# A change to a kernel

A Trainium2 kernel in Tile for eight cores. Each change is traced through the code before it is run; then its result is given, and at the end why.

## The inputs

From the reference program:

~~~python
D_MODEL = 1024
BATCH = 1
SEQ = 256
DEPTH = 2
EPS = 1e-6
MIX_DIM = D_MODEL
CONV_DIM = MIX_DIM // 2
CONV_GROUPS = 8
CONV_K = 3
LSTM_HEADS = 4
LSTM_DIM = MIX_DIM - CONV_DIM
LSTM_DH = LSTM_DIM // LSTM_HEADS
CHUNK = 128
OFF_XIN = 0
OFF_B = OFF_XIN + CONV_DIM
OFF_C = OFF_B + CONV_DIM
OFF_Q = OFF_C + CONV_DIM
OFF_K = OFF_Q + LSTM_DIM
OFF_V = OFF_K + LSTM_DIM
OFF_O = OFF_V + LSTM_DIM
OFF_IF = OFF_O + LSTM_DIM
IN_COLS = OFF_IF + 2 * LSTM_HEADS
N_MEM = 256
X_HEADS = 4
X_DH = D_MODEL // X_HEADS
P_HEADS = 8
N_KEYS = 128
N_EXPERTS = N_KEYS * N_KEYS
P_QDIM = 256
P_HALF = P_QDIM // 2
TOPK = 16
PEER_BLOCK = 128
kernel_name = 'hybrid_conv_mlstm_peer_block'
_drawn_inputs = setup_float32
def setup_float32(seed: int = 0) -> dict:
    key = jax.random.key(0)
    ks = jax.random.split(key, 24)
    def nrm(k, shape, scale):
        return jax.random.normal(k, shape, jnp.float32) * scale
    x = nrm(ks[0], (BATCH, SEQ, D_MODEL), 1.0)
    mem = nrm(ks[1], (BATCH, N_MEM, D_MODEL), 1.0)
    g_mix = 1.0 + nrm(ks[2], (DEPTH, D_MODEL), 0.02)
    w_in = nrm(ks[3], (DEPTH, D_MODEL, IN_COLS), D_MODEL ** -0.5)
    b_i = nrm(ks[4], (DEPTH, LSTM_HEADS), 0.1)
    b_f = 3.0 + nrm(ks[5], (DEPTH, LSTM_HEADS), 0.1)
    b_if = jnp.concatenate([b_i, b_f], axis=-1)
    conv_w = nrm(ks[6], (DEPTH, CONV_K, CONV_DIM), CONV_K ** -0.5)
    conv_b = nrm(ks[7], (DEPTH, CONV_DIM), 0.02)
    g_head = 1.0 + nrm(ks[8], (DEPTH, LSTM_DIM), 0.02)
    w_out = nrm(ks[9], (DEPTH, MIX_DIM, D_MODEL), MIX_DIM ** -0.5)
    g_xattn = 1.0 + nrm(ks[10], (DEPTH, D_MODEL), 0.02)
    g_mem = 1.0 + nrm(ks[11], (DEPTH, D_MODEL), 0.02)
    w_xq = nrm(ks[12], (DEPTH, D_MODEL, D_MODEL), D_MODEL ** -0.5)
    w_xk = nrm(ks[13], (DEPTH, D_MODEL, D_MODEL), D_MODEL ** -0.5)
    w_xv = nrm(ks[14], (DEPTH, D_MODEL, D_MODEL), D_MODEL ** -0.5)
    w_xo = nrm(ks[15], (DEPTH, D_MODEL, D_MODEL), D_MODEL ** -0.5)
    g_ffn = 1.0 + nrm(ks[16], (DEPTH, D_MODEL), 0.02)
    w_pq = nrm(ks[17], (DEPTH, D_MODEL, P_HEADS * P_QDIM), D_MODEL ** -0.5)
    sub_keys = nrm(ks[18], (DEPTH, P_HEADS, 2, N_KEYS, P_HALF), P_HALF ** -0.5)
    u_experts = nrm(ks[19], (DEPTH, N_EXPERTS, D_MODEL), D_MODEL ** -0.5)
    v_experts = nrm(ks[20], (DEPTH, N_EXPERTS, D_MODEL), 0.25)
    g_final = 1.0 + nrm(ks[21], (D_MODEL,), 0.02)
    return {'x': x, 'mem': mem, 'g_mix': g_mix, 'w_in': w_in, 'b_if': b_if, 'conv_w': conv_w,
            'conv_b': conv_b, 'g_head': g_head, 'w_out': w_out, 'g_xattn': g_xattn, 'g_mem': g_mem,
            'w_xq': w_xq, 'w_xk': w_xk, 'w_xv': w_xv, 'w_xo': w_xo, 'g_ffn': g_ffn, 'w_pq': w_pq,
            'sub_keys': sub_keys, 'u_experts': u_experts, 'v_experts': v_experts, 'g_final': g_final}
def setup_float32(seed=0):
    import zlib
    import numpy as np
    out = dict(_drawn_inputs(seed))
    spreads = {}
    factors = {'g_xattn': 7.31, 'g_mem': 5.779, 'g_final': 7.542, 'g_ffn': 3.146}
    for name, (base, spread) in spreads.items():
        noise = np.random.default_rng([zlib.crc32(name.encode()), seed]).standard_normal(out[name].shape)
        drawn = base * np.exp(spread * noise) if base else spread * noise
        out[name] = __import__('jax').numpy.asarray(drawn.astype(out[name].dtype))
    for name, factor in factors.items():
        out[name] = (out[name] * factor).astype(out[name].dtype)
    return out
def setup_inputs():
    return {k: jnp.asarray(v).astype(jnp.bfloat16) for k, v in setup_float32(0).items()}
~~~

## The kernel

This version passes the check below. Parts that the changes do not touch are left out, as marked.

~~~python
import concourse.bass as bass
import concourse.tile as tile
from concourse import mybir
ALL = ("core_a", "core_b", "hbm")
PAIR = ("core_a", "core_b")
BF = mybir.dt.bfloat16
F32 = mybir.dt.float32
HF = mybir.dt.float16
U32 = mybir.dt.uint32
I32 = mybir.dt.int32
OP = mybir.AluOpType
AF = mybir.ActivationFunctionType
# ... lines 13 to 15 left out
T = 256
BLOCKS = [(0, 0, 1, 16), (16, 1, 1, 8), (24, 2, 2, 5), (34, 4, 4, 3), (46, 8, 8, 1)]
def input_shard_spec():
    return {
# ... lines 20 to 32 left out
        "w_pq": (None, None, ALL),
        "sub_keys": (None, ALL, None, None, None),
        "u_experts": (None, ALL, None),
        "v_experts": (None, ALL, None),
    }
def kernel(tc, ins, outs):
    nc = tc.nc
    out = outs[0]
    V, S, P, PE, SP = nc.vector, nc.scalar, nc.gpsimd, nc.tensor, nc.sync
# ... lines 42 to 48 stand in the diff
        tc.psum_pool(name="psum", bufs=4) as pp,
        tc.psum_pool(name="ptr", bufs=1) as pt,
        tc.psum_pool(name="pfill", bufs=3) as pfl,
    ):
        def ps(nm="ps"):
            return pp.tile([128, 512], F32, name=nm, tag="ps")
        def psf(nm="psf"):
            return pfl.tile([128, 512], F32, name=nm, tag="fill")
        def ptilef(nm="trf"):
            return pfl.tile([128, 1024], BF, name=nm, tag="fill")
        fillers = []
        def fill(ns):
            while ns > 0 and fillers:
                try:
                    ns -= next(fillers[0])
                except StopIteration:
                    fillers.pop(0)
            if ns > 0:
                warm(ns)
        def finish(gen):
            while gen in fillers:
# ... lines 70 to 76 stand in the diff
            d = SP.dma_start(out=out, in_=in_)
            if len(bulk) >= 3:
                tc.add_manual_dep(d.ins, bulk[-3].ins.name, mybir.DependencyInfo(mybir.DependencyClass.Sync, mybir.DependencyReason.DATA), reason="load pacing")
            bulk.append(d)
            return d
        def ptile(nm="tr", dt=BF):
            return pt.tile([128, 1024], dt, name=nm, tag="tr")
        pid = SP.partition_id()
        head = pid // 2
        pid_pe = PE.partition_id()
# ... lines 87 to 102 stand in the diff
            t = pool.tile([128, 8, n], BF, name=nm, tag=tag or nm)
            step = 8 if n < 256 else 4
            for k in range(0, 8, step):
                load(t[:, k : k + step, :], src[k * 128 : k * 128 + step * 128, :].rearrange("(k p) n -> p k n", p=128))
# ... lines 107 to 144 stand in the diff
        V.memset(ident[:], 0.0)
        P.affine_select(out=ident[:], in_=ident[:], compare_op=OP.not_equal, fill=1.0, base=0, pattern=[[-1, 128]], channel_multiplier=1)
        ident16 = cp.tile([128, 128], HF, name="ident16")
        V.tensor_copy(ident16[:], ident[:])
        identf = cp.tile([128, 128], F32, name="identf")
        V.tensor_copy(identf[:], ident[:])
        onesf = cp.tile([128, 128], F32, name="onesf")
        V.memset(onesf[:], 1.0)
        tri = cp.tile([128, 128], F32, name="tri")
        P.affine_select(out=tri[:], in_=onesf[:], compare_op=OP.is_ge, fill=0.0, base=0, pattern=[[1, 128]], channel_multiplier=-1)
        cmask = cp.tile([128, 128], BF, name="cmask")
        V.memset(cmask[:], 0.0)
        P.affine_select(out=cmask[:], in_=cmask[:], compare_op=OP.is_ge, fill=-1e30, base=0, pattern=[[1, 128]], channel_multiplier=-1)
        ones_bf = cp.tile([128, 128], BF, name="ones_bf")
        V.memset(ones_bf[:], 1.0)
        wide = cp.tile([128, 512], BF, name="wide")
        V.memset(wide[:], 1.0)
        iota_i = cp.tile([128, 256], I32, name="iota_i")
# ... lines 163 to 168 stand in the diff
        code = cp.tile([128, 54], U32, name="code")
# ... lines 170 to 186 stand in the diff
            with tc.collective(replica_groups=GROUPS, shared_outs=[i[0] for i in items], sems=len(items), stream=turn[0] % 4) as cc:
                incs = [cc.remote_dma_broadcast_einops(dst, src, remote_sem=sem, **{kind: pat}) for sem, (dst, src, kind, pat) in zip(cc.sems, items)]
                for sem, inc, item in zip(cc.sems, incs, items):
                    cc.wait_inc(sem, inc, acquire=[item[0]])
        epsc = cp.tile([128, 1], F32, name="epsc")
        V.memset(epsc[:], EPS)
        def rsqrt(dst, src, scale):
            S.activation(dst, src, AF.Ln, bias=epsc[:], scale=scale)
            S.activation(dst, dst, AF.Exp, scale=-0.5)
        def norm_gather(xT, gcol, nm, lo=False):
            xg = sp.tile([128, T], HF, name="xg")
            V.tensor_scalar(xg[:], xT, gcol, None, OP.mult)
            xgT = ap.tile([128, 8, T], HF, name=f"xgT_{nm}", tag="xgT", bufs=2)
            items = [(xgT[:], xg[:], "repeat", "R p f -> S p R f")]
            parts = [xgT]
            if lo:
                xl = sp.tile([128, T], HF, name="xl")
                V.scalar_tensor_tensor(xl[:], xT, gcol, xg[:], OP.mult, OP.subtract)
                xlT = ap.tile([128, 8, T], HF, name=f"xlT_{nm}", tag="xgT", bufs=2)
                items.append((xlT[:], xl[:], "repeat", "R p f -> S p R f"))
                parts.append(xlT)
            item, part = sumsq(xT)
            items.append(item)
            broadcast(*items)
            return parts, part
        def sumsq(xT):
# ... lines 213 to 219 left out
            part = sp.tile([8, 2, T], BF, name="sspart")
            return (part[:].rearrange("p h t -> p (h t)"), row[:].rearrange("p h t -> p (h t)"), "repeat", "R p f -> S (R p) f"), part
        def rstd_of(part, bc=True, halves=(0, 1), ro=0):
# ... lines 223 to 235 left out
        def proj(dst, w, lo, n, parts):
            for h, xp in enumerate(parts):
                for k in range(8):
                    PE.matmul(dst, lhsT=w[:, k, lo : lo + n], rhs=xp[:, k, :], start=(h == 0 and k == 0), stop=(h == len(parts) - 1 and k == 7))
        def proj_t(dst, w, lo, n, parts, a):
            for h, xp in enumerate(parts):
# ... lines 242 to 258 stand in the diff
                    trm = ptilef("trm")
                    for k in range(8):
                        PE.transpose(trm[:, k * 128 : k * 128 + 128], mem_sb[:, a, k * 128 : k * 128 + 128], ident[:])
                    V.tensor_copy(memT[:, :, a * 128 : a * 128 + 128], trm[:].rearrange("p (k t) -> p k t", k=8))
                    yield 430
                pm = psf("pm")
                for a in range(2):
                    V.tensor_scalar(rdiag[:, a, :], identf[:], rsm[:, a : a + 1], None, OP.mult)
                    PE.matmul(pm[:, a * 128 : a * 128 + 128], lhsT=onesf[:], rhs=rdiag[:, a, :], start=True, stop=True)
                V.tensor_copy(rsmb[:], pm[:, 0:256])
                yield 430
            mg = stg.tile([128, 8, T], HF, name="mg")
            ml = stg.tile([128, 8, T], HF, name="ml")
            def scale(k):
# ... lines 273 to 285 stand in the diff
            proj(pv[:, 0:256], w["wv"], 0, 128, [mg])
            yield 860
            vT = stg.tile([128, T], HF, name="vT")
            V.tensor_tensor(vT[:], pv[:, 0:256], rsmb[:], OP.mult)
            vTa = stg.tile([128, 8, T], HF, name="vTa")
            broadcast((vTa[:], vT[:], "repeat", "R p f -> S p R f"))
            kT = stg.tile([128, 2, 2, T], HF, name="kT")
            pk = psf("pk")
            kf = stg.tile([128, 2, T], F32, name="kf", tag="wT")
            for b in range(2):
                proj(pk[:, b * T : b * T + T], w["wk"], b * 128, 128, [mg, ml])
                yield 1710
# ... lines 298 to 304 stand in the diff
                    k = 2 * k2 + kk
                    for n, (b, h) in enumerate([(0, 0), (0, 1), (1, 0), (1, 1)]):
                        PE.matmul(pq[:, kk * T : kk * T + T], lhsT=wqT[:, b, k, :], rhs=kT[:, h, b, :], start=(n == 0), stop=(n == 3))
                pq2 = pq[:].rearrange("p (k m) -> p k m", k=2)
                S.copy(qk[:, 0, 2 * k2 : 2 * k2 + 2, :], pq2)
# ... lines 310 to 316 stand in the diff
                    for mb in range(2):
                        o = (2 * h + mb) * 128
                        for q in range(2):
                            r = 2 * (2 * hh + h) + q
                            PE.matmul(pvo[:, o : o + 128], lhsT=vTa[:, r, mb * 128 : mb * 128 + 128], rhs=w["wxo"][:, r, :], start=(q == 0), stop=(q == 1))
                S.copy(vo[:, 2 * hh : 2 * hh + 2].rearrange("p h b d -> p (h b d)"), pvo[:])
                yield 430
            dst["vo"] = vo
            kyT = stg.tile([128, 2, 128], BF, name="kyT")
            trk = ptilef("trk")
# ... lines 327 to 333 stand in the diff
                for k in range(8):
                    PE.transpose(trw[:, k * 128 : k * 128 + 128], w["wpq"][:, k, p * 128 : p * 128 + 128], ident[:])
                V.tensor_copy(wT[:], trw[:])
                yield 430
                for h in range(2):
                    pw = psf("pw")
                    for k in range(4):
                        kk = 4 * h + k
                        PE.matmul(pw[:, k * 128 : k * 128 + 128], lhsT=wT[:, kk * 128 : kk * 128 + 128], rhs=kyT[:, p, :], start=True, stop=True)
# ... lines 343 to 353 stand in the diff
                yield 430
                for h in range(2):
                    dst = uT[:, 4 * h : 4 * h + 4, i * 128 : i * 128 + 128]
                    src = tru[:, 512 * h : 512 * h + 512].rearrange("p (k e) -> p k e", k=4)
                    if h == 0:
# ... lines 359 to 370 stand in the diff
                proj_t(pv[:, a * 256 : a * 256 + 130], w, 448, 130, xgT, a)
            rstd, rcol = rstd_of(part)
            gt = sp.tile([128, 2, 2], F32, name="gt")
# ... lines 374 to 388 stand in the diff
            qT = sp.tile([128, T], HF, name="qT")
            V.scalar_tensor_tensor(qT[:], pqk[:, 0:256], 128.0 ** -0.5, rstd, OP.mult, OP.mult)
            kT = sp.tile([128, T], HF, name="kTm")
            V.tensor_tensor(kT[:], pqk[:, 256:512], rstd, OP.mult)
            vv = sp.tile([128, 2, 128], HF, name="vv")
            for a in range(2):
                V.tensor_scalar(vv[:, a, :], pv[:, a * 256 : a * 256 + 128], rcol[:, a : a + 1], None, OP.mult)
            pr = ps("prow")
# ... lines 397 to 405 left out
            V.tensor_tensor(crow[:], pr[0:1, 0:256], nb[:], OP.add)
# ... lines 407 to 411 left out
            V.tensor_scalar(nmrow[:], mrow[:], -1.0, None, OP.mult)
# ... lines 413 to 431 stand in the diff
            pd = ps("pd")
# ... lines 433 to 439 stand in the diff
            PE.matmul(pd[:, 256:384], lhsT=ident[:], rhs=cmask[:], start=False, stop=True)
            dw = sp.tile([128, 384], F32, name="dw")
            S.activation(dw[:, 0:256], pd[:, 0:256], AF.Exp, bias=ccol[:, 0:1])
            S.activation(dw[:, 256:384], pd[:, 256:384], AF.Exp, bias=ccol[:, 1:2])
            pe_ = ps("pen")
            PE.matmul(pe_[:, 0:256], lhsT=onesf[0:1, :], rhs=erow[:], start=True, stop=True)
# ... lines 446 to 466 stand in the diff
            V.scalar_tensor_tensor(dd[:], zo[:], 1.0, dd[:], OP.add, OP.mult)
            S.activation(dd[:], dd[:], AF.Ln)
            S.activation(dd[:], dd[:], AF.Exp, scale=-1.0)
            hl = sp.tile([128, T], F32, name="hl", tag="en")
# ... lines 471 to 479 stand in the diff
            V.scalar_tensor_tensor(yl[:], hl[:], cols[:, 7 + l : 8 + l], hr[:], OP.mult, OP.mult)
# ... lines 481 to 483 left out
            fill(2600)
            pf = ps("pf")
            wo = mid[l]["wo"]
            woc = mid[l]["woc"]
# ... lines 488 to 491 left out
            xn = sp.tile([128, T], F32, name="xT", bufs=2)
# ... lines 493 to 503 stand in the diff
            for n, (xp, h) in enumerate(terms):
                for k in range(8):
                    PE.matmul(pss[:, 0:256], lhsT=xp[:, k, half], rhs=qk[:, h, k, :], start=(n == 0 and k == 0), stop=(n == 2 and k == 7))
            _, rc = rstd_of(part, bc=False, halves=(half,))
            r16 = sp.tile([128, 1], F32, name="r16")
            V.tensor_scalar(r16[:], rc, 1.0 / 16, None, OP.mult)
            mx = sp.tile([128, 1], F32, name="mx")
            V.reduce_max(mx[:], pss[:, 0:256], axis=AX.X)
            V.scalar_tensor_tensor(mx[:], mx[:], -1.0, r16[:], OP.mult, OP.mult)
            pr = sp.tile([128, 256], F32, name="pr", tag="dw")
            z = sp.tile([128, 1], F32, name="z")
            S.activation(pr[:], pss[:, 0:256], AF.Exp, bias=mx[:], scale=r16[:], accum_out=z[:])
# ... lines 516 to 522 stand in the diff
            pT = sp.tile([128, 2, 128], HF, name="pT", tag="yl")
# ... lines 524 to 532 stand in the diff
                    PE.matmul(pf[:, 0:256], lhsT=vo[:, h, b, :], rhs=pTa[:, 2 * h : 2 * h + 2, b, :], start=(h == 0 and b == 0), stop=(h == 3 and b == 1))
# ... lines 534 to 540 stand in the diff
            sv = gp.tile([128, 2, 16], F32, name="sv", bufs=2)
            for h in range(2):
                V.max(sv[:, h, 0:8], sc[:, 2 * a + h, :])
                yield
            for h in range(2):
                V.match_replace(sc2[:, h, :], sv[:, h, 0:8], sc[:, 2 * a + h, :], -3e38)
                yield
# ... lines 548 to 562 left out
            wv = gp.tile([128, 16], F32, name="wv", bufs=2)
# ... lines 564 to 585 left out
            for h in range(2):
                V.tensor_tensor(e[:, h], iota_bf[:, None, 0:16].broadcast_to([128, 16, 16]), rk[:, h, :, None].broadcast_to([128, 16, 16]), OP.is_equal)
                yield
            V.reciprocal(gz[:], gz[:])
            yield
            r48 = gp.tile([128, 3, 16], HF, name="r48", bufs=2)
            V.tensor_scalar(r48[:, 2, :], ge[:], gz[:], None, OP.mult)
            yield
            V.tensor_tensor(e[:], e[:], si[:, :, None, :].broadcast_to([128, 2, 16, 16]), OP.mult)
            yield
# ... lines 596 to 602 stand in the diff
            rT = gp.tile([16, 3, 128], HF, name="rT", bufs=2)
            V.tensor_copy(rT[:], trr[0:16, 0:384].rearrange("p (q t) -> p q t", q=3))
# ... lines 605 to 611 stand in the diff
            V.tensor_tensor(at[:], iota8[:], q[:, 0].broadcast_to([128, 128, 8]), OP.is_equal)
            V.tensor_tensor(bt[:], iota8[:], q[:, 1].broadcast_to([128, 128, 8]), OP.is_equal)
            V.tensor_tensor(at[:], at[:], q[:, 2].broadcast_to([128, 128, 8]), OP.mult)
            return at, bt
        def gates(gs, ab, c):
            at, bt = ab
            for t4 in range(2):
                pg = ps("pg")
                for tt in range(4):
                    t = 4 * t4 + tt
# ... lines 622 to 634 stand in the diff
                pk = ps("psc")
                for k in range(8):
                    PE.matmul(pk[:, 0:256], lhsT=xgT[:, k, a * 128 : a * 128 + 128], rhs=wr[:, k, :], start=(k == 0), stop=(k == 7))
                pks.append(pk)
            rstd, rcol = rstd_of(part)
            while fillers:
                fill(100)
            hT = gp.tile([128, 8, T], HF, name="hT", tag="gr", bufs=2)
# ... lines 643 to 647 left out
            def act_mm(i2):
# ... lines 649 to 655 left out
                if i2 < RAW:
                    an = gp.tile([128, 2, T], F32, name="an", tag="at", bufs=2)
                    S.copy(an[:].rearrange("p b t -> p (b t)"), pa[:])
                    P.tensor_tensor(an[:], an[:], rstd[:, None, :].broadcast_to([128, 2, T]), OP.mult)
                    pas[i2] = an[:].rearrange("p b t -> p (b t)")
            def gelu(i2):
                S.activation(wa[:, 2 * i2 : 2 * i2 + 2, :].rearrange("p i t -> p (i t)"), pas[i2], AF.Gelu)
# ... lines 663 to 670 stand in the diff
            live = [g0, g1]
            while live[0] is g0:
                for g in list(live):
                    if next(g, 1) == 1:
# ... lines 675 to 708 stand in the diff
            S.preload_act_table_set(LNEXP)
            warm(1500)
            ods = []
            for a in range(2):
                for i4 in range(4):
                    wi = wa[:, 4 * i4 : 4 * i4 + 4, a * 128 : a * 128 + 128].rearrange("p i (r t) -> p i r t", r=8)
                    V.tensor_tensor(wi, wi, grs[a][:, :, 4 * i4 : 4 * i4 + 4, :].rearrange("p r i t -> p i r t"), OP.mult)
# ... lines 716 to 734 left out
            xn = sp.tile([128, T], F32, name="xT", bufs=2)
            V.tensor_tensor(xn[:], pz[:, 0:256], xT, OP.add)
            return xn[:]
        def load_woc(l):
            t = wp.tile([64, 8, 128], BF, name=f"woc{l}", tag="woc")
            load(t[:], ins["w_out"][l, 0:512, :].rearrange("(k p) n -> p k n", p=64))
            return t
        def load_out(l):
            return dict(wo=load_wo(l), woc=load_woc(l))
        def until(dst, key):
            while key not in dst:
# ... lines 746 to 786 stand in the diff
        fo = sp.tile([128, 256], HF, name="fo", tag="yl")
        V.tensor_copy(fo[:], trf[:, 0:256])
        fa = ap.tile([128, 8, 256], HF, name="fa", tag="gat", bufs=2)
        item, part = sumsq(xT)
        broadcast(item, (fa[:], fo[:], "repeat", "R p f -> S p R f"))
        _, rcol = rstd_of(part, bc=False)
        yo = ap.tile([128, 2, 8, 128], BF, name="yo", tag="xgT", bufs=2)
# ... lines 794 to 796 left out
~~~

## The check

Each version is built for the chip and then run in the instruction-level simulator with its race detector on. The run must end, and the outputs must be finite and agree with the reference within bounds. A version can fail by a data race, a semaphore race, a deadlock, NaN or inf, wrong values, a read of memory that it has not written, or a refusal by the build. The simulator fills memory that was never written with NaN and refuses most reads of bytes that still belong to an earlier tile. Tile gives a tile its slot at its first write; tiles of one tag take their slots in the order in which the code first writes them, while other ready work may be reordered; a deadlock over slots is found when the kernel is built. The race detector takes semaphore waits and drains, with what follows from them, as order. Queue order serves between TensorE's matmuls and transposes, except in the row-tile case below; on another engine it does not order a compute instruction's write after an earlier compute instruction's read, whatever the distance. It also counts as data races, when nothing orders them, two engines on one PSUM bank and 32-partition quadrant, reads included; two matmuls from different row tiles of one tiling mode into one bank and quadrant; and two Pool instructions in which different Q7 cores both read or both write the same 16 partitions, the cores being counted from each operand's start partition. A wait on an engine's compute instruction covers its earlier compute instructions. Most reads of SBUF or PSUM bytes last written under another tensor's name are refused, padding included.

## Change 1, to the kernel above

~~~diff
--- before.py
+++ after.py
@@ -42,7 +42,7 @@
     with (
         tc.sbuf_pool(name="const", bufs=1) as cp,
         tc.sbuf_pool(name="wts", bufs=1) as wp,
-        tc.sbuf_pool(name="ustage", bufs=3) as usp,
+        tc.sbuf_pool(name="ustage", bufs=5) as usp,
         tc.sbuf_pool(name="experts", bufs=1) as ep,
         tc.sbuf_pool(name="act", bufs=1) as ap,
         tc.sbuf_pool(name="small", bufs=1) as sp,
@@ -70,7 +70,7 @@
                 fill(100)
         def warm(ns):
             pw = psf("warm")
-            for _ in range(max(1, int(ns) // 213)):
+            for _ in range(max(1, int(ns) // 480)):
                 PE.matmul(pw[:], lhsT=ones_bf[:], rhs=wide[:], start=True, stop=True)
         bulk = []
         def load(out, in_):
@@ -87,16 +87,19 @@
         par = pid_pe % 2
         x_sb = cp.tile([128, 2, 128], BF, name="x_sb")
         S.dma_start(out=x_sb[:], in_=ins["x"][0].rearrange("(a p) d -> p a d", p=128))
+        gvec = cp.tile([32, 128], BF, name="gvec")
+        V.memset(gvec[:], 0.0)
+        S.dma_start(out=gvec[0:2, :], in_=ins["g_mix"][:, :])
+        S.dma_start(out=gvec[2:4, :], in_=ins["g_xattn"][:, :])
+        S.dma_start(out=gvec[4:6, :], in_=ins["g_ffn"][:, :])
+        S.dma_start(out=gvec[6:7, :], in_=ins["g_final"][:].rearrange("(a d) -> a d", a=1))
         vecs = cp.tile([64, 128], BF, name="vecs")
         V.memset(vecs[:], 0.0)
-        S.dma_start(out=vecs[0:2, :], in_=ins["g_mix"][:, :])
-        S.dma_start(out=vecs[2:4, :], in_=ins["g_xattn"][:, :])
-        S.dma_start(out=vecs[4:6, :], in_=ins["g_ffn"][:, :])
-        S.dma_start(out=vecs[6:7, :], in_=ins["g_final"][:].rearrange("(a d) -> a d", a=1))
-        S.dma_start(out=vecs[7:9, :], in_=ins["g_head"][:, :])
-        S.dma_start(out=vecs[9:15, 0:64], in_=ins["conv_w"][:, :, :].rearrange("l k c -> (l k) c"))
-        S.dma_start(out=vecs[15:17, 0:64], in_=ins["conv_b"][:, :])
-        S.dma_start(out=vecs[17:33, :], in_=ins["g_mem"][:, :].rearrange("l (k d) -> (l k) d", d=128))
+        def load_vecs():
+            P.dma_start(out=vecs[7:9, :], in_=ins["g_head"][:, :])
+            P.dma_start(out=vecs[9:15, 0:64], in_=ins["conv_w"][:, :, :].rearrange("l k c -> (l k) c"))
+            P.dma_start(out=vecs[15:17, 0:64], in_=ins["conv_b"][:, :])
+            P.dma_start(out=vecs[17:33, :], in_=ins["g_mem"][:, :].rearrange("l (k d) -> (l k) d", d=128))
         bif_row = cp.tile([1, 2, 2], BF, name="bif_row")
         SP.dma_start(out=bif_row[0:1], in_=ins["b_if"][:, :].rearrange("l (q h) -> l q h", h=4)[:, :, bass.ds(head, 1)].rearrange("l q o -> o l q"))
         def load_kxn(pool, nm, src, n, eng, tag=None):
@@ -107,38 +110,34 @@
             return t
         def load_win(l):
             t = wp.tile([128, 8, 706], BF, name=f"win{l}", tag="win")
+            win[l] = t
             w = ins["w_in"][l]
-            segs = [
-                (448, 128, head * 128 + 2560),
-                (576, 1, head + 3584),
-                (577, 1, head + 3588),
-                (192, 128, head * 128 + 1536),
-                (320, 128, head * 128 + 2048),
-                (578, 128, head * 128 + 3072),
-                (0, 64, pid * 64),
-                (64, 64, pid * 64 + 1024),
-                (128, 64, pid * 64 + 512),
+            groups = [
+                [(448, 128, head * 128 + 2560), (576, 1, head + 3584), (577, 1, head + 3588)],
+                [(192, 128, head * 128 + 1536), (320, 128, head * 128 + 2048)],
+                [(578, 128, head * 128 + 3072)],
+                [(0, 64, pid * 64), (64, 64, pid * 64 + 1024), (128, 64, pid * 64 + 512)],
             ]
-            for o, n, c in segs:
-                load(t[:, :, o : o + n], w[:, bass.ds(c, n)].rearrange("(k p) n -> p k n", p=128))
-            return t
+            for g in groups:
+                for o, n, c in g:
+                    load(t[:, :, o : o + n], w[:, bass.ds(c, n)].rearrange("(k p) n -> p k n", p=128))
+                yield
         def load_wo(l):
             t = wp.tile([128, 4, 128], BF, name=f"wout{l}", tag="wout")
             load(t[:], ins["w_out"][l, 512:1024, :].rearrange("(k p) n -> p k n", p=128))
             return t
-        win = [load_win(0), None]
-        stage_cm = tc.sbuf_pool(name="stage", bufs=1)
-        stg = stage_cm.__enter__()
-        mem_sb = stg.tile([128, 2, 1024], BF, name="mem_sb", tag="wqT")
-        def load_mid(l):
-            wv = load_kxn(stg, f"wv{l}", ins["w_xv"][l], 128, SP, tag="wv")
-            wk = load_kxn(stg, f"wk{l}", ins["w_xk"][l], 256, SP, tag="wk")
-            wq = load_kxn(stg, f"wq{l}", ins["w_xq"][l], 256, SP, tag="wq")
-            wxo = load_kxn(stg, f"wxo{l}", ins["w_xo"][l], 128, SP, tag="wxo")
-            wpq = load_kxn(stg, f"wpq{l}", ins["w_pq"][l], 256, SP, tag="wpq")
-            keys = stg.tile([128, 2, 128], BF, name=f"keys{l}", tag="keys")
-            load(keys[:], ins["sub_keys"][l, 0].rearrange("p k c -> k p c"))
-            return dict(wk=wk, wv=wv, wq=wq, wxo=wxo, wpq=wpq, keys=keys)
+        win = [None, None]
+        def load_mid(l, stg):
+            w = {}
+            w["wv"] = load_kxn(stg, f"wv{l}", ins["w_xv"][l], 128, SP)
+            w["wk"] = load_kxn(stg, f"wk{l}", ins["w_xk"][l], 256, SP)
+            yield w
+            w["wq"] = load_kxn(stg, f"wq{l}", ins["w_xq"][l], 256, SP)
+            w["wxo"] = load_kxn(stg, f"wxo{l}", ins["w_xo"][l], 128, SP)
+            w["wpq"] = load_kxn(stg, f"wpq{l}", ins["w_pq"][l], 256, SP)
+            w["keys"] = stg.tile([128, 2, 128], BF, name=f"keys{l}")
+            load(w["keys"][:], ins["sub_keys"][l, 0].rearrange("p k c -> k p c"))
+            yield w
         LNEXP = "natural_log_exp_and_others"
         S.preload_act_table_set(LNEXP)
         ident = cp.tile([128, 128], BF, name="ident")
@@ -163,6 +162,30 @@
         P.iota(iota_i[:], pattern=[[1, 256]], base=0, channel_multiplier=0)
         iota_bf = cp.tile([128, 128], HF, name="iota_bf")
         V.tensor_copy(iota_bf[:], iota_i[:, 0:128])
+        load_vecs()
+        cols = cp.tile([128, 64], F32, name="cols")
+        gcols = cp.tile([128, 8], F32, name="gcols")
+        trv = ptile("trv")
+        PE.transpose(trv[:, 0:32], gvec[:], ident[0:32, 0:32])
+        V.tensor_copy(gcols[:], trv[:, 0:8])
+        trx = ptile("trx")
+        for a in range(2):
+            PE.transpose(trx[:, a * 128 : a * 128 + 128], x_sb[:, a, :], ident[:])
+        x0 = sp.tile([128, T], F32, name="xT", bufs=2)
+        V.tensor_copy(x0[:], trx[:, 0:256])
+        xT = x0[:]
+        bif = cp.tile([128, 2, 2], F32, name="bif")
+        taps = cp.tile([64, 6, 64], BF, name="taps")
+        def make_cols():
+            trv = ptile("trv")
+            PE.transpose(trv[:, 0:64], vecs[:], ident[0:64, 0:64])
+            V.tensor_copy(cols[:], trv[:, 0:64])
+            ps0 = ps("psbif")
+            PE.matmul(ps0[:, 0:4], lhsT=ones_bf[0:1, :], rhs=bif_row[:].rearrange("p l q -> p (l q)"), start=True, stop=True)
+            V.tensor_copy(bif[:].rearrange("p l q -> p (l q)"), ps0[:, 0:4])
+        def make_taps():
+            for i in range(6):
+                V.tensor_scalar(taps[:, i, :], ident[0:64, 0:64], cols[0:64, 9 + i : 10 + i], None, OP.mult)
         iota8 = cp.tile([128, 128, 8], HF, name="iota8")
         V.tensor_copy(iota8[:], iota_i[:, 0:128, None].broadcast_to([128, 128, 8]))
         rank16 = iota8[:, 0:16, :]
@@ -170,17 +193,6 @@
         code_i = iota_i[:].rearrange("p (i j) -> p i j", i=16)
         for o, i0, ni, nj in BLOCKS:
             V.tensor_copy(code[:, o : o + ni * nj].rearrange("p (i j) -> p i j", i=ni), code_i[:, i0 : i0 + ni, 0:nj].bitcast(U32))
-        trv = ptile("trv")
-        PE.transpose(trv[:, 0:64], vecs[:], ident[0:64, 0:64])
-        cols = cp.tile([128, 64], F32, name="cols")
-        V.tensor_copy(cols[:], trv[:, 0:64])
-        ps0 = ps("psbif")
-        PE.matmul(ps0[:, 0:4], lhsT=ones_bf[0:1, :], rhs=bif_row[:].rearrange("p l q -> p (l q)"), start=True, stop=True)
-        bif = cp.tile([128, 2, 2], F32, name="bif")
-        V.tensor_copy(bif[:].rearrange("p l q -> p (l q)"), ps0[:, 0:4])
-        taps = cp.tile([64, 6, 64], BF, name="taps")
-        for i in range(6):
-            V.tensor_scalar(taps[:, i, :], ident[0:64, 0:64], cols[0:64, 9 + i : 10 + i], None, OP.mult)
         turn = [0]
         def broadcast(*items):
             turn[0] += 1
@@ -242,17 +254,18 @@
                 for k in range(8):
                     PE.matmul(dst, lhsT=xp[:, k, a * 128 : a * 128 + 128], rhs=w[:, k, lo : lo + n], start=(h == 0 and k == 0), stop=(h == len(parts) - 1 and k == 7))
         rsm = cp.tile([128, 2], F32, name="rsm")
-        memT = stg.tile([128, 8, T], BF, name="memT")
+        memT = cp.tile([128, 8, T], BF, name="memT")
         rsmb = cp.tile([128, T], F32, name="rsmb")
-        def load_mem():
+        def load_mem(mem_sb):
             for a in range(2):
                 load(mem_sb[:, a, :], ins["mem"][0, a * 128 : a * 128 + 128, :])
-        def prep_gen(l, w, dst):
+        def prep_gen(l, w, dst, stg, mem_sb=None):
             if l == 0:
                 ssm = cp.tile([128, 2], F32, name="ssm")
                 junk = stg.tile([128, 1024], BF, name="junk", tag="wT")
                 for a in range(2):
                     S.activation(junk[:], mem_sb[:, a, :], AF.Square, accum_out=ssm[:, a : a + 1])
+                    yield 600
                 rsqrt(rsm[:], ssm[:], 1.0 / 1024)
                 rdiag = stg.tile([128, 2, 128], F32, name="rdiag")
                 for a in range(2):
@@ -273,13 +286,14 @@
                 gm = cols[:, 17 + 8 * l + k : 18 + 8 * l + k]
                 S.activation(mg[:, k, :], memT[:, k, :], AF.Copy, scale=gm)
                 V.scalar_tensor_tensor(ml[:, k, :], memT[:, k, :], gm, mg[:, k, :], OP.mult, OP.subtract)
-            wqT = stg.tile([128, 2, 8, 128], BF, name="wqT")
+            for k in range(8):
+                scale(k)
+                yield 400
+            wqT = stg.tile([128, 2, 8, 128], BF, name="wqT", tag="wqT")
             for b in range(2):
                 trq = ptilef("trq")
                 for k in range(8):
                     PE.transpose(trq[:, k * 128 : k * 128 + 128], w["wq"][:, k, b * 128 : b * 128 + 128], ident[:])
-                for k in range(4):
-                    scale(4 * b + k)
                 yield 430
                 V.tensor_copy(wqT[:, b], trq[:].rearrange("p (k d) -> p k d", k=8))
             pv = psf("pv")
@@ -298,7 +312,7 @@
                 V.tensor_tensor(kf[:, b], pk[:, b * T : b * T + T], rsmb[:], OP.mult)
                 S.copy(kT[:, 0, b], kf[:, b])
                 V.tensor_tensor(kT[:, 1, b], kf[:, b], kT[:, 0, b], OP.subtract)
-            qk = wp.tile([128, 2, 8, T], HF, name=f"qk{l}")
+            qk = wp.tile([128, 2, 8, T], HF, name=f"qk{l}", tag="qk")
             for k2 in range(4):
                 pq = psf("pqk")
                 for kk in range(2):
@@ -310,7 +324,7 @@
                 yield 860
                 V.tensor_tensor(qk[:, 1, 2 * k2 : 2 * k2 + 2, :], pq2, qk[:, 0, 2 * k2 : 2 * k2 + 2, :], OP.subtract)
             dst["qk"] = qk
-            vo = wp.tile([128, 4, 2, 128], HF, name=f"vo{l}")
+            vo = wp.tile([128, 4, 2, 128], HF, name=f"vo{l}", tag="vo")
             for hh in range(2):
                 pvo = psf("pvw")
                 for h in range(2):
@@ -327,7 +341,7 @@
             for p in range(2):
                 PE.transpose(trk[:, p * 128 : p * 128 + 128], w["keys"][:, p, :], ident[:])
             V.tensor_copy(kyT[:].rearrange("p b t -> p (b t)"), trk[:, 0:256])
-            wr = wp.tile([128, 8, 256], HF, name=f"wr{l}")
+            wr = wp.tile([128, 8, 256], HF, name=f"wr{l}", tag="wr")
             for p in range(2):
                 wT = stg.tile([128, 1024], BF, name="wT", tag="wT")
                 trw = ptilef("trw")
@@ -343,11 +357,11 @@
                     S.copy(wr[:, 4 * h : 4 * h + 4, p * 128 : p * 128 + 128], pw[:].rearrange("p (k n) -> p k n", k=4))
                 yield 430
             dst["wr"] = wr
-        def u_gen(l, uT):
-            prev = None
+        def u_gen(l, uT, vt):
             for i in range(16):
                 un = usp.tile([128, 1024], BF, name="un")
                 load(un[:], ins["u_experts"][l, i * 128 : i * 128 + 128, :])
+                load(vt[:, i, :], ins["v_experts"][l, i * 128 : i * 128 + 128, :])
                 tru = ptilef("tru")
                 for k in range(8):
                     PE.transpose(tru[:, k * 128 : k * 128 + 128], un[:, k * 128 : k * 128 + 128], ident[:])
@@ -359,12 +373,11 @@
                         V.tensor_copy(dst, src)
                     else:
                         S.copy(dst, src)
-        def load_v(l, vt, lo, hi):
-            for i in range(lo, hi):
-                load(vt[:, i, :], ins["v_experts"][l, i * 128 : i * 128 + 128, :])
         def mixer(l, xT):
             w = win[l]
-            xgT, part = norm_gather(xT, cols[:, l : l + 1], f"mix{l}", lo=(l == 0))
+            xgT, part = norm_gather(xT, gcols[:, l : l + 1], f"mix{l}", lo=(l == 0))
+            if l == 0:
+                make_cols()
             fill(2600)
             pv = ps("pvg")
             for a in range(2):
@@ -374,15 +387,12 @@
             for a in range(2):
                 V.scalar_tensor_tensor(gt[:, :, a], pv[:, a * 256 + 128 : a * 256 + 130], rcol[:, a : a + 1], bif[:, l, :], OP.mult, OP.add)
             nf = sp.tile([128, 2], F32, name="nf")
-            V.tensor_scalar(nf[:], gt[:, 1, :], -1.0, None, OP.mult)
-            af = sp.tile([128, 2], F32, name="af")
-            V.tensor_tensor(af[:], nf[:], gt[:, 1, :], OP.max)
-            ef = sp.tile([128, 2], F32, name="ef")
-            S.activation(ef[:], af[:], AF.Exp, scale=-1.0)
+            V.tensor_scalar(nf[:], gt[:, 1, :], -1.0, 80.0, OP.mult, OP.min)
             lf = sp.tile([128, 2], F32, name="lf")
-            S.activation(lf[:], ef[:], AF.Ln, bias=1.0)
+            S.activation(lf[:], nf[:], AF.Exp)
+            S.activation(lf[:], lf[:], AF.Ln, bias=1.0)
             nlf = sp.tile([128, 2], F32, name="nlf")
-            V.scalar_tensor_tensor(nlf[:], nf[:], 0.0, lf[:], OP.max, OP.add)
+            V.scalar_tensor_tensor(nlf[:], gt[:, 1, :], -1.0, lf[:], OP.mult, OP.max)
             pqk = ps("pqk")
             proj(pqk[:, 0:256], w, 192, 128, xgT)
             proj(pqk[:, 256:512], w, 320, 128, xgT)
@@ -413,19 +423,8 @@
             V.tensor_scalar(erow[:], erow[:], 42.0, None, OP.min)
             po = ps("po")
             proj(po[:, 0:256], w, 578, 128, xgT)
-            zo = sp.tile([128, T], F32, name="zo")
-            V.tensor_tensor(zo[:], po[:, 0:256], rstd, OP.mult)
-            V.tensor_scalar(zo[:], zo[:], -42.0, None, OP.max)
-            S.activation(zo[:], zo[:], AF.Exp, scale=-1.0)
             pcv = ps("pcv")
             proj(pcv[:, 0:256], w, 0, 128, xgT)
-            u1 = sp.tile([64, T], F32, name="u1")
-            V.tensor_tensor(u1[:], pcv[0:64, 0:256], rstd[0:64], OP.mult)
-            u2 = sp.tile([64, T], F32, name="u2")
-            V.tensor_tensor(u2[:], pcv[64:128, 0:256], rstd[64:128], OP.mult)
-            u = sp.tile([64, T + 2], HF, name="u")
-            V.memset(u[:, 0:2], 0.0)
-            V.tensor_tensor(u[:, 2 : T + 2], u1[:], u2[:], OP.mult)
             pss = ps("pss")
             PE.matmul(pss[:, 0:256], lhsT=kT[:, 0:128], rhs=qT[:], start=True, stop=True)
             PE.matmul(pss[:, 256:384], lhsT=kT[:, 128:256], rhs=qT[:, 128:256], start=True, stop=True)
@@ -433,7 +432,7 @@
             for a in range(2):
                 PE.matmul(pd[:, 384 + a : 385 + a], lhsT=crow[:, a * 128 : a * 128 + 128], rhs=onesf[0:1, 0:1], start=True, stop=True)
             ccol = sp.tile([128, 2], F32, name="ccol")
-            V.tensor_copy(ccol[:], pd[:, 384:386])
+            S.copy(ccol[:], pd[:, 384:386])
             PE.matmul(pd[:, 0:256], lhsT=onesf[0:1, :], rhs=nmrow[:], start=True, stop=False)
             PE.matmul(pd[:, 0:128], lhsT=ident[:], rhs=cmask[:], start=False, stop=True)
             PE.matmul(pd[:, 256:384], lhsT=onesf[0:1, :], rhs=nmrow[:, 128:256], start=True, stop=False)
@@ -446,21 +445,33 @@
             en = sp.tile([128, T], F32, name="en")
             S.activation(en[:], pe_[:, 0:256], AF.Exp)
             proj(pcv[0:64, 256:512], w, 128, 64, xgT)
+            zo = sp.tile([128, T], F32, name="zo")
+            V.tensor_tensor(zo[:], po[:, 0:256], rstd, OP.mult)
+            V.tensor_scalar(zo[:], zo[:], -42.0, None, OP.max)
+            S.activation(zo[:], zo[:], AF.Exp, scale=-1.0)
+            u1 = sp.tile([64, T], F32, name="u1")
+            V.tensor_tensor(u1[:], pcv[0:64, 0:256], rstd[0:64], OP.mult)
+            u2 = sp.tile([64, T], F32, name="u2")
+            V.tensor_tensor(u2[:], pcv[64:128, 0:256], rstd[64:128], OP.mult)
+            u = sp.tile([64, T + 2], HF, name="u")
+            V.memset(u[:, 0:2], 0.0)
+            V.tensor_tensor(u[:, 2 : T + 2], u1[:], u2[:], OP.mult)
+            sd = sp.tile([128, 384], HF, name="sd")
+            V.tensor_tensor(sd[:], pss[:, 0:384], dw[:], OP.mult)
             bg = sp.tile([64, T], F32, name="bg", tag="u2")
             V.tensor_tensor(bg[:], pcv[0:64, 256:512], rstd[0:64], OP.mult)
-            sd = sp.tile([128, 384], HF, name="sd")
-            V.tensor_tensor(sd[:], pss[:, 0:384], dw[:], OP.mult)
             pn = ps("pn")
             PE.matmul(pn[:, 256:512], lhsT=ones_bf[:], rhs=sd[:, 0:256], start=True, stop=False)
             PE.matmul(pn[:, 384:512], lhsT=ones_bf[:], rhs=sd[:, 256:384], start=False, stop=True)
             PE.matmul(pn[:, 0:256], lhsT=vv[:, 0, :], rhs=sd[:, 0:256], start=True, stop=False)
             PE.matmul(pn[:, 128:256], lhsT=vv[:, 1, :], rhs=sd[:, 256:384], start=False, stop=True)
+            if l == 0:
+                make_taps()
             pcc = ps("pcc")
             for k in range(3):
                 PE.matmul(pcc[0:64, 0:256], lhsT=taps[:, 3 * l + k, :], rhs=u[:, k : k + T], start=(k == 0), stop=(k == 2))
             yc = sp.tile([64, T], HF, name="yc")
             V.scalar_tensor_tensor(yc[:], pcc[0:64, 0:256], cols[0:64, 15 + l : 16 + l], bg[:], OP.add, OP.mult)
-            fill(2500)
             dd = sp.tile([128, T], F32, name="dd")
             S.activation(dd[:], pn[:, 256:512], AF.Abs)
             V.tensor_tensor(dd[:], dd[:], en[:], OP.max)
@@ -471,9 +482,9 @@
             V.tensor_tensor(hl[:], pn[:, 0:256], dd[:], OP.mult)
             hsq = sp.tile([128, T], HF, name="hsq")
             S.activation(hsq[:], hl[:], AF.Square)
+            fill(2600)
             ph = ps("ph")
             PE.matmul(ph[:, 0:256], lhsT=ones_bf[:], rhs=hsq[:], start=True, stop=True)
-            fill(1500)
             hr = sp.tile([128, T], F32, name="hr", tag="zo")
             rsqrt(hr[:], ph[:, 0:256], 1.0 / 128)
             yl = sp.tile([128, T], HF, name="yl")
@@ -493,11 +504,10 @@
             V.tensor_tensor(xn[:], pf[:, 0:256], xT, OP.add)
             return xn[:]
         def xattn(l, xT):
-            (xgT, xlT), part = norm_gather(xT, cols[:, 2 + l : 3 + l], f"xa{l}", lo=True)
-            if l == 0:
-                until(prep[0], "qk")
+            (xgT, xlT), part = norm_gather(xT, gcols[:, 2 + l : 3 + l], f"xa{l}", lo=True)
             fill(2600)
-            qk, vo = prep[l]["qk"], prep[l]["vo"]
+            until(prep[l], "qk")
+            qk = prep[l]["qk"]
             half = bass.ds(par * 128, 128)
             pss = ps("xs")
             terms = [(xgT, 0), (xgT, 1), (xlT, 0)]
@@ -516,7 +526,7 @@
             V.reciprocal(z[:], z[:])
             pb = sp.tile([128, 256], HF, name="pb")
             V.tensor_scalar(pb[:], pr[:], z[:], None, OP.mult)
-            fill(1700)
+            fill(900)
             trp = ptile("trp", HF)
             for b in range(2):
                 PE.transpose(trp[:, b * 128 : b * 128 + 128], pb[:, b * 128 : b * 128 + 128], ident16[:])
@@ -524,9 +534,9 @@
             V.tensor_copy(pT[:], trp[:, 0:256].rearrange("p (b t) -> p b t", b=2))
             pTa = ap.tile([128, 8, 2, 128], HF, name=f"pTa{l}", tag="gat", bufs=2)
             broadcast((pTa[:].rearrange("p r b t -> p r (b t)"), pT[:].rearrange("p b t -> p (b t)"), "repeat", "R p f -> S p R f"))
-            if l == 0:
-                until(prep[0], "vo")
-            fill(2200)
+            fill(1300)
+            until(prep[l], "vo")
+            vo = prep[l]["vo"]
             pf = ps("xf")
             for h in range(4):
                 for b in range(2):
@@ -534,7 +544,7 @@
             xn = sp.tile([128, T], F32, name="xT", bufs=2)
             V.tensor_tensor(xn[:], pf[:, 0:256], xT, OP.add)
             return xn[:]
-        def route(l, a, pk, rcol, sc, sc2, dst):
+        def route(gp, l, a, pk, rcol, sc, sc2, dst):
             sca = sc[:, 2 * a : 2 * a + 2, :]
             V.scalar_tensor_tensor(sca.bitcast(U32), pk[:, 0:256].rearrange("p (a k) -> p a k", a=2).bitcast(U32), 0xFFFFFF80, iota_i[:, None, 0:128].bitcast(U32).broadcast_to([128, 2, 128]), OP.bitwise_and, OP.bitwise_or)
             yield
@@ -596,7 +606,7 @@
             with nc.allow_low_precision("one nonzero integer below 128 per sum"):
                 V.tensor_reduce(r48[:, 0:2, :], e[:], axis=AX.X, op=OP.add)
             dst.append(r48)
-        def send_routes(r48):
+        def send_routes(gp, r48):
             trr = ptile("trr", HF)
             for q in range(3):
                 PE.transpose(trr[0:16, q * 128 : q * 128 + 128], r48[:, q, :], ident16[:])
@@ -605,7 +615,7 @@
             prs = gp.tile([128, 3, 16], HF, name="prs", bufs=2)
             broadcast((prs[:], rT[:], "rearrange", "R m q (S t) -> S (R m) q t"))
             return prs
-        def one_hots(prs, c):
+        def one_hots(gp, prs, c):
             at = gp.tile([128, 128, 8], HF, name="at", tag="at", bufs=2)
             bt = gp.tile([128, 128, 8], HF, name="bt", tag="bt", bufs=2)
             q = prs[:, :, None, 8 * c : 8 * c + 8]
@@ -622,13 +632,11 @@
                     PE.matmul(pg[:, tt * 128 : tt * 128 + 128], lhsT=bt[:, :, t], rhs=at[:, :, t], start=True, stop=True)
                 o = 8 * c + 4 * t4
                 S.copy(gs[:, :, :, o : o + 4].rearrange("p s i t -> p t (s i)"), pg[:].rearrange("p (t i) -> p t i", t=4))
-        def peer(l, xT):
-            (xgT,), part = norm_gather(xT, cols[:, 4 + l : 5 + l], f"pe{l}")
+        def peer(l, xT, gp):
+            (xgT,), part = norm_gather(xT, gcols[:, 4 + l : 5 + l], f"pe{l}")
             uT, vt = experts[l]
             fill(2200)
-            if l == 0:
-                until(prep[0], "wr")
-                until(prep[1], "wr")
+            until(prep[l], "wr")
             wr = prep[l]["wr"]
             pks = []
             for a in range(2):
@@ -663,8 +671,8 @@
             sc = gp.tile([128, 4, 128], F32, name="sc")
             sc2 = gp.tile([128, 2, 2, 128], F32, name="sc2")
             d0, d1 = [], []
-            g0 = route(l, 0, pks[0], rcol, sc, sc2[:, 0], d0)
-            g1 = route(l, 1, pks[1], rcol, sc, sc2[:, 1], d1)
+            g0 = route(gp, l, 0, pks[0], rcol, sc, sc2[:, 0], d0)
+            g1 = route(gp, l, 1, pks[1], rcol, sc, sc2[:, 1], d1)
             for _ in range(7):
                 next(g0)
             act_mm(0)
@@ -675,34 +683,34 @@
                         live.remove(g)
             act_mm(1)
             act_mm(2)
-            prs0 = send_routes(d0[0])
+            prs0 = send_routes(gp, d0[0])
             for _ in g1:
                 pass
             act_mm(3)
             gelu(0)
             gelu(1)
             gelu(2)
-            prs1 = send_routes(d1[0])
+            prs1 = send_routes(gp, d1[0])
             act_mm(4)
             gelu(3)
             gss = [gp.tile([128, 8, 16, 16], HF, name="gs", bufs=2) for _ in range(2)]
             grs = [gp.tile([128, 8, 16, 16], HF, name="gr", tag="gr", bufs=2) for _ in range(2)]
             def send_gates(a):
                 broadcast((grs[a][:].rearrange("p r i t -> p r (i t)"), gss[a][:].rearrange("p s i t -> p s (i t)"), "rearrange", "R p S f -> S p R f"))
-            ab = one_hots(prs0, 0)
+            ab = one_hots(gp, prs0, 0)
             act_mm(5)
             gates(gss[0], ab, 0)
             gelu(4)
-            ab = one_hots(prs0, 1)
+            ab = one_hots(gp, prs0, 1)
             act_mm(6)
             gelu(5)
             gates(gss[0], ab, 1)
             send_gates(0)
-            ab = one_hots(prs1, 0)
+            ab = one_hots(gp, prs1, 0)
             act_mm(7)
             gelu(6)
             gates(gss[1], ab, 0)
-            ab = one_hots(prs1, 1)
+            ab = one_hots(gp, prs1, 1)
             gelu(7)
             gates(gss[1], ab, 1)
             send_gates(1)
@@ -746,41 +754,42 @@
                 fill(100)
         def new_experts(l):
             return ep.tile([128, 8, 2048], BF, name=f"uT{l}", tag="uT"), ep.tile([128, 16, 1024], BF, name=f"vt{l}", tag="vt")
-        trx = ptile("trx")
-        for a in range(2):
-            PE.transpose(trx[:, a * 128 : a * 128 + 128], x_sb[:, a, :], ident[:])
-        x0 = sp.tile([128, T], F32, name="xT", bufs=2)
-        V.tensor_copy(x0[:], trx[:, 0:256])
-        xT = x0[:]
         ENG = {mybir.EngineType.PE, mybir.EngineType.Activation, mybir.EngineType.DVE}
-        mid, prep, experts = [load_out(0), None], [{}, {}], [None, None]
-        load_mem()
-        midw = load_mid(0)
-        experts[0] = new_experts(0)
-        with tc.manual_schedule(engines=ENG):
-            fillers.append(prep_gen(0, midw, prep[0]))
-            xT = mixer(0, xT)
-            load_v(0, experts[0][1], 0, 8)
-            fillers.append(prep_gen(1, load_mid(1), prep[1]))
-            fillers.append(u_gen(0, experts[0][0]))
-            xT = xattn(0, xT)
-            load_v(0, experts[0][1], 8, 16)
-            while len(fillers) > 1:
-                fill(100)
-        stage_cm.__exit__(None, None, None)
-        with tc.sbuf_pool(name="peer", bufs=1, reuse_waits="tile") as gp:
-            with tc.manual_schedule(engines=ENG):
-                xT = peer(0, xT)
-                win[1] = load_win(1)
-                mid[1] = load_out(1)
-                experts[1] = new_experts(1)
-                fillers.append(u_gen(1, experts[1][0]))
-                xT = mixer(1, xT)
-                load_v(1, experts[1][1], 0, 16)
-                xT = xattn(1, xT)
-                xT = peer(1, xT)
+        mid, prep, experts = [None, None], [{}, {}], [None, None]
+        wgen = load_win(0)
+        next(wgen)
+        for l in range(2):
+            with tc.sbuf_pool(name=f"stage{l}", bufs=1, reuse_waits="tile") as stg:
+                mem_sb = None
+                if l == 0:
+                    mem_sb = stg.tile([128, 2, 1024], BF, name="mem_sb", tag="wqT")
+                    load_mem(mem_sb)
+                    next(wgen)
+                mgen = load_mid(l, stg)
+                midw = next(mgen)
+                if l == 0:
+                    for _ in wgen:
+                        pass
+                    mid[0] = load_out(0)
+                next(mgen)
+                experts[l] = new_experts(l)
+                fillers.append(prep_gen(l, midw, prep[l], stg, mem_sb))
+                fillers.append(u_gen(l, *experts[l]))
+                with tc.manual_schedule(engines=ENG):
+                    if l == 0:
+                        warm(4000)
+                    xT = mixer(l, xT)
+                    xT = xattn(l, xT)
+                    until(prep[l], "wr")
+            with tc.sbuf_pool(name=f"peer{l}", bufs=1, reuse_waits="tile") as gp:
+                with tc.manual_schedule(engines=ENG):
+                    xT = peer(l, xT, gp)
+                    if l == 0:
+                        for _ in load_win(1):
+                            pass
+                        mid[1] = load_out(1)
         xf = sp.tile([128, T], HF, name="xf", tag="ao")
-        V.tensor_scalar(xf[:], xT, cols[:, 6:7], None, OP.mult)
+        V.tensor_scalar(xf[:], xT, gcols[:, 6:7], None, OP.mult)
         trf = ptile("trf", HF)
         for a in range(2):
             PE.transpose(trf[:, a * 128 : a * 128 + 128], xf[:, a * 128 : a * 128 + 128], ident16[:])
~~~

### Trace

1. The hunks in order.
 - `ustage` goes from 3 to 5 slots.
 - `warm` issues fewer matmuls.
 - Gains move into a new `gvec` [32,128]. The remaining `vecs` rows load from Pool through `load_vecs`.
 - `load_win` and `load_mid` become generators; stage tiles take per-layer pools.
 - `cols`, `gcols`, `taps`, `bif` and `x0` are built earlier or through `make_cols`/`make_taps`.
 - `memT` moves to `cp`. `qk`, `vo` and `wr` take one tag each for both layers.
 - `scale` gets its own loop; `u_gen` also loads `vt`.
 - The mixer gets a new softplus, `ccol` on ScalarE, and later `zo`, `u1`, `u2`, `u`.
 - `xattn` and `peer` wait per layer, `gp` becomes a parameter, and the driver becomes a loop over `stage{l}` and `peer{l}`.

2. `gvec`: is every byte read also written? `V.memset(gvec[:], 0.0)` covers all 32 rows, then DMAs fill rows 0:2, 2:4, 4:6 and 6:7. The transpose takes [32,128] against `ident[0:32, 0:32]` into 32 BF columns, an even contiguous run, which the Trainium skill (PSUM) says lands each element at its own address. `gcols` copies columns 0:8 and row 7 is zero. Consumers use l, 2+l, 4+l and 6:7, matching the rows.

3. `vecs` keeps its 64-row memset, and Pool DMAs fill 7:9, 9:15, 15:17 and 17:33. Source and destination are both BF, so no cast. Can `cols` be read before it is written? `load_vecs()` is emitted after `iota_bf`; `make_cols()` runs in `mixer(0)` right after `norm_gather`, which now takes `gcols`. Filler work that reads `cols` is `scale(k)` in `prep_gen`, and the first printed `fill` is `fill(2600)` after `make_cols`. The earlier `warm(4000)` calls `warm`, not `fill`, so no generator advances. `bif` is first read at `gt`, later still. `taps` is first read at `pcc`, after `make_taps()`; layer 1 reads the same `taps`, whose six slices were all made.

4. Generators. `load_win(0)`: the first `next` emits group 0, the second group 1, and `for _ in wgen` groups 2 and 3. `win[l] = t` is set before any load. The segments are the same nine. `load_mid`: the first `next` returns the dict `w`, the second fills `wq`, `wxo`, `wpq` and `keys` into that same dict, so `midw` holds all before `prep_gen` runs. `load_win(1)` is exhausted by its loop. Its `win` slot was last read in `mixer(0)`, emitted earlier.

5. Single-slot tags: is an old tile touched after the new one's first write?
 - `qk`: layer 0 read in `xattn(0)`; layer 1 written by `prep_gen(1)`, which first advances in `mixer(1)`.
 - `vo`: the same. `wr`: read in `peer(0)` by `pks`, all earlier.
 - Stage tag `wqT`: `mem_sb` is read by the squares and the `trm` transposes, then `wqT` is written.
 - Tag `wT`: `junk`, `kf`, then two `wT`, each done before the next.
 - `uT`/`vt`: layer 1 loads are emitted in `mixer(1)` or later, after `peer(0)`.
 In each case the last reader stands before the next first write.

6. Filler exhaustion. `fill` advances only `fillers[0]`, so `prep_gen` ends before `u_gen` starts. `until(prep[l], "wr")`: after the last `yield 430` the next advance sets `dst["wr"]` and raises StopIteration, so the loop ends. `stage{l}` closes only after that, while `u_gen` continues with `usp` and `ep` tiles and no stage tile. `peer` drains with `while fillers`, so layer 1 begins with an empty list. `memT`, `rsm` and `rsmb` sit in `cp`, hence layer 1's `scale` reads layer 0's values.

7. `u_gen` loads: step i emits `un`, then `vt[:, i, :]`, then the transposes. At i=0 to 4 there are fresh slots; at i=5 the load waits on transposes of step 0; at i=15 on step 10. Pacing waits on `bulk[-3]`, always earlier. Every dependence points back in emission order, so no cycle closes.

8. PSUM tag `ps`, four slots, is the place where delayed readers could jam. `po` is now read only at `zo`, after `pe_` is written. At `pd`, live tiles are `po`, `pcv`, `pss`, `pd`: four. `pe_` needs a fifth. Does one come free? `pd`'s last readers are the two `dw` activations, emitted before `pe_`'s matmul, and they need only `pd` and `ccol`. If instead the slot of `po` were wanted, `zo`'s multiply on VectorE needs only `po` and `rstd`, with nothing before it in that queue waiting on `pe_`. Either way it advances. At `pn`, `po`, `pd`, `pen`, `pcv` and `pss` all have their last readers emitted. The lines that read `prow` are partly left out, but the printed neighbours place them before `po`.

9. `pcv`: `proj(pcv[0:64, 256:512])` now comes before `u1` and `u2` read columns 0:256. Its start flag clears bits over bank and quadrants; the skill says only bits are cleared, data stay. No later matmul accumulates into 0:256, and the reads follow under Tile's bank tracking. `rstd` must be in SBUF, since Pool reads it in `act_mm`, so these keep one PSUM input each.

10. `S.copy(ccol[:], pd[:, 384:386])`: ScalarE may read PSUM; the matmuls that follow into that bank wait on it through Tile. The later `start=True` on 0:256 and 256:384 clear bits only between closed groups: 256:384 opens after 0:256 has had its `cmask` add.

11. The softplus: nf = min(-f, 80), lf = ln(1+exp(nf)), nlf = max(-f, lf). For f=3: exp(-3)=0.0498, ln gives 0.0486, and max(-3, 0.0486) is right. The exp does not overflow, since exp(80) is about 5.5e34. The input and output shapes are [128,2] throughout.

12. Moved vector work: `bg` shares tag `u2`, and `u2`'s last read (the write of `u`) precedes it. `zo` precedes `hr`; `en` is read by `dd` before `hl`. `sd` needs `pss` and `dw`, both complete. Order holds.

13. Space: `memT` moves 4096 bytes from stage to const, `ustage` adds 4096, `gvec` and `gcols` 288. One slot instead of two saves 8192 for `qk`, 2048 for `vo` and 4096 for `wr`. Both phases shrink.

14. Pool overlap: `stage1` reuses `peer0` bytes, and `peer1` those of `stage1`, each with `reuse_waits="tile"`. Remote cores write `vTa` there. Can a peer write it while `peer0` tiles are read? `shared_outs` names `vTa`, and a collective's ready signals hold its peers back, so its release should follow the overlapping tiles. The builder's handling of this is not printed, though `grs` in the peer pool rests on the same mechanism.

15. Forecast: nothing found fails. The riskiest new access is the remote write of `vTa` over `peer0`'s bytes, closed by `shared_outs` and the collective's ready signals; next is the later read of `po`, closed by the `dw` activations that free `pd`. A pass is expected.

Verdict before the run: it passes the check (chance of passing: 80 in 100).

### Result

The version passed the check.

## Why change 1 passed

A near version read memory that it had not written, or went out of bounds:

~~~text
concourse.bass_interp.WorkerFailure: Worker process crashed during simulation: 1 (exit code 1), 2 (exit code 1), 3 (exit code 1), 4 (exit code 1), 5 (exit code 1), 6 (exit code 1), 7 (exit code 1), 8 (exit code 1)
Worker 1 raised RuntimeError: Attempt to read data for sbuf tensor cols_168 (id: 20) accessed memory that's uninitialized
(The other workers' errors are in this exception's `raised`, and on stderr.)
~~~

From that version to this one:

~~~diff
--- before.py
+++ after.py
@@ -376,5 +376,5 @@
         def mixer(l, xT):
             w = win[l]
-            xgT, part = norm_gather(xT, cols[:, l : l + 1], f"mix{l}", lo=(l == 0))
+            xgT, part = norm_gather(xT, gcols[:, l : l + 1], f"mix{l}", lo=(l == 0))
             if l == 0:
                 make_cols()
~~~

The early read of the gains in layer 0 is where this most easily breaks. The change postpones the one write of `cols`: `V.tensor_copy(cols[:], trv[:, 0:64])` now stands inside `make_cols()`, which `mixer` calls after `norm_gather`. But `norm_gather` begins with `V.tensor_scalar(xg[:], xT, gcol, None, OP.mult)`, so its gain column must exist before that call.

`xgT, part = norm_gather(xT, gcols[:, l : l + 1], f"mix{l}", lo=(l == 0))` keeps it right. `gcols` is written at setup by `V.tensor_copy(gcols[:], trv[:, 0:8])` from `gvec`, whose rows 0:2 hold `g_mix`; the rest is zeroed or loaded.

The near version differs in that line alone and passes `cols[:, l : l + 1]`. Its message names an uninitialized read of `cols_168`, which fits: at l=0 the reader stands before the only writer in the code. The likely reading instruction is that multiply, as the message names no instruction. A dependence on earlier writers cannot order a read after a write that comes later in the code, so waits would not mend it. Even with bytes present, row 0 of the new `vecs` is only zeroed, so the gain would be 0 (not run).

The rule, from the message and the check: memory must be written before it is read.

On a chip. No chip run of this version is shown, and a pass in the simulator leaves that open.

The trace in hindsight. Step 3 decided it: it asks whether `cols` can be read before it is written and closes this with `norm_gather`, "which now takes `gcols`"; step 2 shows that `gcols` holds the gains.

One step is false in part. Step 7: "At i=0 to 4 there are fresh slots" holds for layer 0 only; `usp` outlives the layer, so layer 1's i=0 to 4 reuse the slots of layer 0's steps 11 to 15. Those are earlier too, so its conclusion stands.

Step 14 rested on unprinted builder behaviour, and step 8 partly on left-out lines about `prow`. The pass settles that neither fails: the `ps` slots when the kernel is built, the `vTa` reuse in the simulator. Step 15 ranked `vTa` riskiest, while the near run broke at `cols`.

To carry over. When a setup write is postponed into a helper called inside a function, list every earlier reader of that tensor, arguments passed to calls before the helper included, and check that each takes its data from something already written.
